# A change to a kernel

A Trainium2 kernel in Tile. Each change is traced through the code before it is run; then its result is given, and at the end why.

## The inputs

From the reference program:

~~~python
D_MODEL = 1024
BATCH = 1
SEQ = 256
DEPTH = 1
CHUNK = 64
GLA_HEADS = 4
GLA_DK = 64
GLA_DV = 128
GLA_GATE_RANK = 16
GLA_TAU = 16.0
ATT_HEADS = 8
ATT_DH = 64
IDX_HEADS = 8
IDX_DH = 32
TOPK_MAX = 256
Q_BLOCK = CHUNK
REL_BUCKETS = 32
REL_MAX_DIST = 128
N_GROUPS = 4
EXPERTS_PER_GROUP = 8
N_EXPERTS = N_GROUPS * EXPERTS_PER_GROUP
EXPERT_TOPK = 2
D_EXPERT = 128
EPS = 1e-6
GLA_QK_W = GLA_HEADS * GLA_DK
GLA_V_W = GLA_HEADS * GLA_DV
ATT_W = ATT_HEADS * ATT_DH
IDX_Q_W = IDX_HEADS * IDX_DH
SPLITS = (GLA_QK_W, GLA_QK_W, GLA_V_W, GLA_V_W, GLA_GATE_RANK, ATT_W, ATT_W, ATT_W, IDX_Q_W, IDX_DH, IDX_HEADS, D_MODEL, D_MODEL)
D_IN = 2 * GLA_QK_W + 2 * GLA_V_W + GLA_GATE_RANK + 3 * ATT_W + IDX_Q_W + IDX_DH + IDX_HEADS + 2 * D_MODEL
DEPTH_2 = 2
N_A_LAYERS = DEPTH_2 // 2
N_B_LAYERS = DEPTH_2 - N_A_LAYERS
D_FF = 2816
D_RNN = 1344
N_LRU_BLOCKS = 16
LRU_BLOCK = D_RNN // N_LRU_BLOCKS
CONV_WIDTH = 4
LRU_C = 8.0
N_HEADS = 16
HEAD_DIM = 64
Q_BLOCK_2 = 128
def setup_inputs(seed=0):
    out = dict(first_inputs(seed))
    for name, value in second_inputs(seed + 1).items():
        if name != "x":
            out[name + "_2"] = value
    return out
def setup_inputs(seed=0):
    import zlib
    import numpy as np
    out = dict(_drawn_inputs(seed))
    spreads = {}
    factors = {'g_gla': 4.161,
     'g_q': 8.0,
     'g_k': 8.0,
     'b_re': 8.0,
     'rg_b_a_2': 21.656,
     'rg_b_x_2': 8.0,
     'rel_bias': 3.267,
     'b_rg': 6.391,
     'ffn1_post_g_2': 2.727,
     'ffn2_post_g_2': 3.395,
     'kv_norm_g_2': 2.914}
    for name, (base, spread) in spreads.items():
        noise = np.random.default_rng([zlib.crc32(name.encode()), seed]).standard_normal(out[name].shape)
        drawn = base * np.exp(spread * noise) if base else spread * noise
        out[name] = jnp.asarray(drawn.astype(out[name].dtype))
    for name, factor in factors.items():
        out[name] = (out[name] * factor).astype(out[name].dtype)
    return out
~~~

## The kernel

This version passes the check below. Parts that the changes do not touch are left out, as marked.

~~~python
import math
from contextlib import ExitStack
import numpy as np
import concourse.bass as bass
import concourse.tile as tile
from concourse import mybir
F32 = mybir.dt.float32
FR = mybir.dt.float32r
I32 = mybir.dt.int32
ALU = mybir.AluOpType
AF = mybir.ActivationFunctionType
AX = mybir.AxisListType
PSUM = bass.MemoryType.PSUM
D = 1024
# ... lines 15 to 17 left out
RNN = 1344
RT = 11
RP = RT * 128
# ... lines 21 to 26 stand in the diff
NEG = -1.0e30
FILL = -3.0e38
MARK = -3.3e38
PAIRS = [(m, k) for m in range(RT) for k in range(RT)
# ... lines 31 to 37 left out
def _rows(w, r0, nk):
    return w[r0:r0 + 128 * nk].reshape(nk, 128, -1).transpose(1, 0, 2).reshape(128, -1)
def _rows4(w, c0):
    return w.reshape(4, 128, 1024)[:, :, c0:c0 + 512].transpose(1, 0, 2).reshape(128, -1)
def _bucket():
# ... lines 43 to 45 left out
    large = 8 + (np.log(nf / np.float32(8)) / np.float32(math.log(16)) * np.float32(8)).astype(np.int32)
    large = np.minimum(large, 15)
    return np.where(rel > 0, 16, 0) + np.where(n < 8, n, large)
def constants():
    p = np.arange(128)[:, None]
    c = np.arange(128)[None, :]
    parts = [
# ... lines 53 to 64 left out
    cst = np.ascontiguousarray(np.concatenate([np.asarray(a, np.float32) for a in parts], 1))
    oh = np.ascontiguousarray((np.arange(32)[:, None] == _bucket()[None, :]).astype(np.float32))
    return cst, oh, np.eye(128, dtype=np.float32)
C_ID, C_LT, C_TS, C_TI, C_CI, C_CA, C_AD, C_IO, C_ON, C_W4, C_W8, C_GO = (
# ... lines 69 to 71 left out
def pack(i):
# ... lines 73 to 97 left out
    def ffn(n, l):
        g, u, d = (i[f'{n}_w_{s}_2'][l] for s in ('gate', 'up', 'down'))
        for j in range(NJ):
            ch.append(_cols(g, 256 * j))
            ch.append(_cols(u, 256 * j))
            if 2 <= j < NJ + 2 - TAIL[n, l]:
                ch.append(_rows(d, 256 * (j - 2), 2))
        for j in range(NJ - TAIL[n, l], NJ):
            ch.append(_rows(d, 256 * j, 2))
    ffn('ffn1', 0)
# ... lines 108 to 114 stand in the diff
    wa, wx = i['rg_w_a_2'][0], i['rg_w_x_2'][0]
    for m, k in PAIRS:
        for s, ww in enumerate((wa, wx)):
# ... lines 118 to 121 left out
                m0, m1 = max(lo, m * 128), min(hi, m * 128 + 128)
                if k0 < k1 and m0 < m1:
                    t[k0 - k * 128:k1 - k * 128, m0 - m * 128:m1 - m * 128] = ww[b, k0 - lo:k1 - lo, m0 - lo:m1 - lo]
# ... lines 125 to 131 stand in the diff
        ch.append(_rows(ro, 256 * j, 2))
    ffn('ffn2', 0)
    kv = i['w_kv_2']
    for j in (4, 5, 6, 7, 0, 1, 2, 3):
        ch.append(_cols(kv, 256 * j))
    ffn('ffn1', 1)
# ... lines 138 to 141 left out
    ffn('ffn2', 1)
    cst, oh, idn = constants()
    def rt(v):
        v = v.reshape(-1, RNN)
        v = np.concatenate([v, z(v.shape[0], RP - RNN)], 1)
        return v.reshape(-1, RT, 128).transpose(2, 0, 1).reshape(128, -1)
# ... lines 148 to 151 left out
    out = {
        'ws': np.stack(ch),
        'cst': cst, 'oh': oh, 'idn': idn,
# ... lines 155 to 160 left out
        'x': i['x'].reshape(T, D),
    }
    return {k: np.ascontiguousarray(v) for k, v in out.items()}
def build(tc, A, out, dbg=None, stop=None, lookback=(5, 8, 8)):
    nc = tc.nc
    dbg = dbg or (lambda name, ap: None)
    with ExitStack() as ctx:
        _build(tc, nc, A, out, dbg, stop, lookback, ctx)
def _build(tc, nc, A, out, dbg, stop, wbufs, ctx):
    E = ctx.enter_context
    V, S, G, PE = nc.vector, nc.scalar, nc.gpsimd, nc.tensor
    cp = E(tc.tile_pool(name="cp", bufs=1))
    mm = E(tc.tile_pool(name="mm", bufs=2, space=PSUM))
    wr = E(tc.tile_pool(name="wr", bufs=wbufs[0]))
    wh = E(tc.tile_pool(name="wh", bufs=wbufs[1]))
    wl = E(tc.tile_pool(name="wl", bufs=wbufs[2]))
    sm = E(tc.tile_pool(name="sm", bufs=4))
    tp = E(tc.tile_pool(name="tp", bufs=3))
    gp = E(tc.tile_pool(name="gp", bufs=2))
    xp = E(tc.tile_pool(name="xp", bufs=1))
    dr = E(tc.tile_pool(name="dr", bufs=1, space=bass.MemoryType.DRAM))
    def pm(tag="A"):
        return mm.tile([128, 512], F32, name="ps" + tag)
    def wide(tag):
        return [pm(tag), pm(tag)]
    def half(tag="half"):
        return tp.tile([128, 512], F32, name=tag, bufs={"half": 3, "hA": 4, "hC": 4}[tag])
    def accs2():
        return [[pm("C"), pm("C")], [pm("D"), pm("D")]]
# ... lines 190 to 192 left out
    class Chunk:
        def __init__(self, nk, eng="AVAV", pool=None):
            src = A['ws'][ci[0]]
            ci[0] += 1
            self.per = nk // 2
            self.t = []
            for q in range(2):
                hi = (pool or wh).tile([128, 1024], FR, name="hi")
                lo = (pool or wl).tile([128, 1024], FR, name="lo")
                rq = wr.tile([128, 1024], F32, name="raw")
                nc.sync.dma_start(rq, src[:, q * 1024:q * 1024 + 1024])
                if eng[2 * q] == "A":
                    S.copy(hi, rq)
                else:
                    V.tensor_copy(hi, rq)
                (V if eng[2 * q + 1] == "V" else G).tensor_tensor(lo, rq, hi.bitcast(F32), op=ALU.subtract)
                self.t.append(tuple(z.rearrange("p (k n) -> p k n", k=self.per) for z in (hi, lo)))
        def at(self, k, c0, n):
            return tuple(z[:, k % self.per, c0:c0 + n] for z in self.t[k // self.per])
    class Plain:
        def __init__(self, hi, lo):
            self.t = (hi, lo)
        def at(self, k, c0, n):
            return tuple(z[:, k, c0:c0 + n] for z in self.t)
    def split(hi, lo, src):
        S.copy(hi, src)
        V.tensor_tensor(lo, src, hi.bitcast(F32), op=ALU.subtract)
# ... lines 220 to 230 left out
    def ix(w, *s):
        return tuple(q[s] for q in w)
    h = cp.tile([128, 2, D], F32, name="h")
    xr = A['x'].rearrange("(a p) d -> p a d", p=128)
    idt = cp.tile([128, 128], F32, name="idt")
    nc.sync.dma_start(h[:, 0], xr[:, 0])
    cst = cp.tile([128, A['cst'].shape[1]], F32, name="cst")
    mhalf = cp.tile([128, 8], F32, name="mhalf")
    V.memset(mhalf, -0.5)
    S.activation(sm.tile([128, 8], F32, name="m8"), mhalf, AF.Square)
    flip = cst[:, C_ID:C_ID + 128]
    ones = cst[:, C_ON:C_ON + 128]
    def gain(name):
        t = gp.tile([128, D], F32, name="g")
        nc.sync.dma_start(t, bcast_rows(A['bg'][BG.index(name):BG.index(name) + 1], D))
        return t
    def rsq(y, v, n):
        G.tensor_tensor(y, v, mhalf[:, 0:n], op=ALU.pow)
    def rstd(parts, mul=1.0, meanwhile=lambda j: None):
        ss = sm.tile([128, 2], F32, name="ss")
        v = sm.tile([128, 1], F32, name="v")
# ... lines 252 to 262 stand in the diff
    def transpose_split(src, dst, tt, k0, ptag="B"):
        p = pm(ptag)
# ... lines 265 to 267 left out
        s = (slice(None), slice(k0, k0 + 4), slice(tt * 128, tt * 128 + 128))
# ... lines 269 to 271 left out
    def pre_a(tt, gb, r=None):
        parts = []
        for hf in range(2):
            s = slice(hf * 512, hf * 512 + 512)
            o = half()
            V.tensor_tensor(o, h[:, tt, s], gb[:, s], op=ALU.mult)
            parts.append(o)
        r = r or hnorm(tt)
        V.tensor_scalar(parts[0], parts[0], r, None, op0=ALU.mult)
        S.activation(parts[1], parts[1], AF.Copy, scale=r)
        return parts, r
    def pre_b(tt, parts, dst, ptag="B"):
        for hf in range(2):
            transpose_split(parts[hf], dst, tt, hf * 4, ptag)
    def pre(tt, gb, dst):
        pre_b(tt, pre_a(tt, gb)[0], dst)
    def newx(n="x"):
        return xp.tile([128, 8, T], FR, name=n + "h"), xp.tile([128, 8, T], FR, name=n + "l")
    def ws(o, W, c0, x, nk=8):
        for k in range(nk):
            mm3(o, W.at(k, c0, 128), ix(x, slice(None), k), k == 0, k == nk - 1)
    def ts(o, x, tt, W, c0, n, nk=8):
        for k0 in range(0, nk, 4):
            for a, b in ((0, 0), (0, 1), (1, 0)):
                for k in range(k0, k0 + 4):
                    mmf(o, x[a][:, k, tt * 128:tt * 128 + 128], W.at(k, c0, n)[b], a + b + k == 0,
                        a == 1 and k == nk - 1)
    def kchunk(eng="AVAV"):
        return Chunk(8, eng)
    def attend_a(qT_, kT_, g4, qt, bias, op, add=None):
        nk = 128 * (qt + 1)
        ps = [pm("A").rearrange("p (a k) -> p a k", a=2) for _ in range(2)]
        for a in range(2):
            for pq in range(2):
                r0 = 64 * pq
                mmf(ps[pq][:, a, 0:nk], qT_[r0:r0 + 64, g4 * 2 + a, qt * 128:qt * 128 + 128],
                    kT_[r0:r0 + 64, g4 * 2 + a, 0:nk])
        out = []
        for pq in range(2):
            lg = half(("hA", "hC")[pq]).rearrange("p (a k) -> p a k", a=2)[:, :, 0:nk]
            mx = sm.tile([128, 2], F32, name="mx2")
            sr = sm.tile([128, 2], F32, name="sr2")
            for a in range(2):
                V.tensor_tensor_reduce(out=lg[:, a], in0=ps[pq][:, a, 0:nk], in1=bias(pq, a), scale=1.0, scalar=FILL,
                                       op0=op, op1=ALU.max, accum_out=mx[:, a:a + 1])
            if add is None:
                V.tensor_scalar(mx, mx, -1.0, None, op0=ALU.mult)
            else:
                V.tensor_tensor(mx, mx, add(pq), op=ALU.add)
                V.scalar_tensor_tensor(mx, mx, -1.0, add(pq), op0=ALU.mult, op1=ALU.add)
# ... lines 322 to 328 left out
    def attend_b(lgs, v, g4, qt, out_split, eye, tag="C"):
# ... lines 330 to 340 left out
        for a in range(2):
            for kt in range(qt + 1):
                for pq in range(2):
                    hh = g4 * 4 + 2 * a + pq
                    r0 = 64 * pq
# ... lines 346 to 354 left out
    gb = gain('g_mix')
    nc.sync.dma_start(idt, A['idn'])
    X = newx()
# ... lines 358 to 364 left out
    with ExitStack() as fctx:
# ... lines 366 to 381 left out
        def add_ts(nj, tag, done, eng="AVAP"):
# ... lines 383 to 486 left out
        for tt in range(2):
# ... lines 488 to 491 left out
        S.activation(e, e, AF.Exp, scale=-1.0)
        S.activation(e, e, AF.Ln, bias=ones[:, 0:1])
        V.scalar_tensor_tensor(ls, pz, 0.0, e, op0=ALU.min, op1=ALU.subtract)
        fill()
        wiT = []
        for tt in range(2):
# ... lines 498 to 511 left out
        for tt in range(2):
# ... lines 513 to 517 left out
        S.activation(e2, ps, AF.Exp, scale=1.0 / 16)
        S.activation(dec.rearrange("p a c -> p (a c)"), pd[:, 0:8], AF.Exp, scale=1.0 / 16)
        V.tensor_tensor(ka, kaps[0], e2, op=ALU.mult)
        mb, mneg = [], []
        for qt in range(2):
            nk = 128 * (qt + 1)
            sc = ft.tile([128, 256], F32, name="q", bufs=4)[:, 0:nk]
            for hp in range(4):
                p = pm("AB"[hp % 2]).rearrange("p (a k) -> p a k", a=2)
                for a in range(2):
                    hh = hp + 4 * a
                    r0 = 32 * hp
# ... lines 530 to 552 left out
        for c in (0, 2, 1, 3):
            r0 = 64 * (c % 2)
# ... lines 555 to 575 left out
        of = []
# ... lines 577 to 592 left out
        for tt in range(2):
# ... lines 594 to 624 left out
        def biases(qt, g4):
            nk = 128 * (qt + 1)
            bts = []
            for pq in range(2):
# ... lines 629 to 631 left out
                G.tensor_tensor(bt, bt, mb[qt].rearrange("p (o k) -> p o k", o=1).to_broadcast([128, 2, nk]),
                                op=ALU.add)
                bts.append(bt)
            return bts
        def at_a(i):
            bts = biases(*order[i])
            lgs[i] = attend_a(qT, kT, order[i][1], order[i][0], lambda pq, a: bts[pq][:, a], ALU.add)
# ... lines 639 to 653 left out
        def mixed(s, p):
            t, x0, x1 = flat(gbt, s), flat(mx[0], s), flat(mx[1], s)
            V.scalar_tensor_tensor(t, t, 1.0, p, op0=ALU.add, op1=ALU.mult)
            V.tensor_tensor(t, t, flat(prod, s), op=ALU.add)
            S.activation(x0, t, AF.Copy, scale=0.5)
            V.scalar_tensor_tensor(x1, t, 0.5, x0.bitcast(F32), op0=ALU.mult, op1=ALU.subtract)
# ... lines 660 to 665 left out
    with ExitStack() as mctx:
        ME = mctx.enter_context
        mp = ME(tc.tile_pool(name="mp", bufs=1))
        mt = ME(tc.tile_pool(name="mt", bufs=2))
        gb = gain('g_ffn')
        xs = (mp.tile([128, 2, D], FR, name="xsh"), mp.tile([128, 2, D], FR, name="xsl"))
        oh = mp.tile([128, 2, 4], F32, name="oh")
        wi = mp.tile([128, 2, 8], F32, name="wi")
        po = accs2()
        WO = [Chunk(2) for _ in range(4)]
        def w_out(tt, k0, k1):
            for nh in range(2):
                for k in range(k0, k1):
                    mm3(po[tt][nh], ix(mx, slice(None), k, slice(tt * 128, tt * 128 + 128)),
                        WO[k // 2].at(k % 2, nh * 512, 512), k == 0, k == 7)
                if k1 == 8:
                    s = slice(nh * 512, nh * 512 + 512)
                    V.tensor_tensor(h[:, tt, s], po[tt][nh], h[:, tt, s], op=ALU.add)
        def first_max(v, n, w0, o, mval):
            q = mt.tile([128, 8], F32, name="fq")
            qm = sm.tile([128, 1], F32, name="fm")
# ... lines 687 to 708 stand in the diff
            for k in range(8):
                mmf(p[:, 0:36], turned[k // 4][:, (k % 4) * 128:(k % 4) * 128 + 128], wrt[:, k], k == 0, k == 7)
# ... lines 711 to 723 stand in the diff
            V.tensor_scalar(ng, gm, -1.0, None, op0=ALU.mult)
            ex = mt.tile([128, 4], F32, name="ex")
            S.activation(ex, L[:, 0:4], AF.Exp, bias=ng, accum_out=gs)
            el = mt.tile([128, 8], F32, name="el")
            V.tensor_scalar(el, L[:, 4:12], oh[:, tt, 0:1], None, op0=ALU.mult)
            for g in range(1, 4):
                V.scalar_tensor_tensor(el, L[:, 4 + 8 * g:12 + 8 * g], oh[:, tt, g:g + 1], el, op0=ALU.mult, op1=ALU.add)
            o1 = mt.tile([128, 8], F32, name="o1")
            o2 = mt.tile([128, 8], F32, name="o2")
            first_max(el, 8, C_W8, o1, m1)
            V.scalar_tensor_tensor(el, o1, FILL, el, op0=ALU.mult, op1=ALU.add)
            first_max(el, 8, C_W8, o2, m2)
            e2 = col("e2")
            V.tensor_scalar(e2, m2, m1, None, op0=ALU.subtract)
            S.activation(e2, e2, AF.Exp)
            dn = col("dn")
            V.scalar_tensor_tensor(dn, e2, 1.0, gs, op0=ALU.add, op1=ALU.mult)
            V.reciprocal(dn, dn)
            V.scalar_tensor_tensor(o1, o2, e2, o1, op0=ALU.mult, op1=ALU.add)
            V.tensor_scalar(wi[:, tt], o1, dn, None, op0=ALU.mult)
        w_out(0, 0, 4)
        w_out(1, 0, 4)
# ... lines 746 to 753 stand in the diff
        rk = mp.tile([128, 2], F32, name="rk")
        for tt in range(2):
            p = pm()
            mmf(p[:, 0:4], ones, cst[:, C_GO:C_GO + 4], True, False)
            if tt:
# ... lines 759 to 772 stand in the diff
                for tt in range(2):
                    for q in range(2):
                        k0 = (part * 2 + k) * 128
                        mmf(p[:, k * 256:k * 256 + 256], xs[q][:, tt, k0:k0 + 128], sel[:, tt], tt + q == 0, tt + q == 2)
            s = slice(part * 2, part * 2 + 2)
            for g in range(2):
                split(xg[g][0][:, s], xg[g][1][:, s], p.rearrange("p (k g s) -> p g k s", k=2, g=2)[:, g])
        def weights_of(sel, g, pool=mt):
            cb = pool.tile([128, 8], F32, name="cb")
            p = pm("B")
            for tt in range(2):
                mmf(p[:, 0:8], sel[:, tt, g * 128:g * 128 + 128].bitcast(F32), wi[:, tt], tt == 0, tt == 1)
            V.tensor_copy(cb, p[:, 0:8])
            return cb
        def slots_of(sel, g, pool=mt):
            sT = pool.tile([128, 2, 128], FR, name="sT")
            p = pm("B")
            for tt in range(2):
                PE.transpose(p[:, tt * 128:tt * 128 + 128], sel[:, tt, g * 128:g * 128 + 128].bitcast(F32), idt)
            S.copy(sT, p[:, 0:256].rearrange("p (a t) -> p a t", a=2))
            return sT
        def gate(p, cb, e, pool=mt):
# ... lines 795 to 798 left out
        def turned_split(t, pool=mt):
            p = pm("B")
            PE.transpose(p[:, 0:128], t, idt)
            hd = (pool.tile([128, 128], FR, name="hdh"), pool.tile([128, 128], FR, name="hdl"))
            split(hd[0], hd[1], p[:, 0:128])
            return hd
        def halves(ya):
            yg = [tuple(half(n).bitcast(FR) for n in ("hA", "hC")) for _ in range(2)]
# ... lines 807 to 809 left out
        def scatter(yg, sT, tt, nh):
            s = slice(nh * 512, nh * 512 + 512)
            p = pm("B")
# ... lines 813 to 822 stand in the diff
        nmax = mp.tile([128, 1], F32, name="nmax")
        nint = mp.tile([128, 1], I32, name="nint")
        V.tensor_reduce(nmax, p[:, 0:4], axis=AX.X, op=ALU.max)
# ... lines 826 to 833 left out
        S.activation(e, e, AF.Exp, scale=-1.0)
        V.tensor_scalar(s_, e, 2.0, None, op0=ALU.add)
        V.reciprocal(s_, s_)
        V.tensor_tensor(s_, s_, e, op=ALU.mult)
        V.tensor_tensor(s2, s_, s_, op=ALU.mult)
        V.memset(po, 1.0 / 17)
        for q in (15, 13, 11, 9, 7, 5, 3, 1):
            V.tensor_tensor(po, po, s2, op=ALU.mult)
            V.tensor_scalar(po, po, 1.0 / q, None, op0=ALU.add)
        V.scalar_tensor_tensor(po, s_, 2.0, po, op0=ALU.mult, op1=ALU.mult)
        V.tensor_scalar(e, lam, -1.0, 0.0, op0=ALU.mult, op1=ALU.max)
        V.tensor_tensor(po, po, e, op=ALU.add)
# ... lines 846 to 848 left out
        def quarter_chunk(c, q):
            raw = half()
            nc.sync.dma_start(raw, A['ws'][c][:, q * 512:q * 512 + 512])
            w = tuple(half(n).bitcast(FR) for n in ("hA", "hC"))
            split(*w, raw)
            return w
        def overflow():
            many = nc.values_load(nint[0:1, 0:1], min_val=0, max_val=T)
            with tc.If(many > 128), ExitStack() as oc:
                ob = oc.enter_context(tc.tile_pool(name="ob", bufs=1))
                r_ = ob.tile([128, 2], F32, name="rk2")
                V.tensor_scalar(r_, rk, -128.0, None, op0=ALU.add)
                xg = tuple(mt.tile([128, 8, 128], FR, name=n, bufs=3) for n in ("xgh", "xgl"))
                sel = ob.tile([128, 2, 128], FR, name="osel")
                for g in range(4):
                    for tt in range(2):
                        V.tensor_scalar(sel[:, tt], cst[:, C_IO + g * 128:C_IO + g * 128 + 128], r_[:, tt:tt + 1], None,
                                        op0=ALU.is_equal)
                    for k in range(8):
                        p = pm("B")
                        for tt in range(2):
                            for q in range(2):
                                mmf(p[:, 0:128], xs[q][:, tt, k * 128:k * 128 + 128], sel[:, tt], tt + q == 0, tt + q == 2)
                        split(xg[0][:, k], xg[1][:, k], p[:, 0:128])
                    cb = weights_of(sel, 0, ob)
                    sT = slots_of(sel, 0, ob)
                    ya = [pm("C") for _ in range(2)]
                    for e in range(8):
                        c = c0 + (g * 4 + e // 2) * 3
                        p = pm()
                        for q in range(4):
                            w = quarter_chunk(c + 2 * (e % 2), q)
                            for k in range(2):
                                mm3(p[:, 0:256], ix(xg, slice(None), 2 * q + k),
                                    tuple(z[:, k * 256:k * 256 + 256] for z in w), q + k == 0, q + k == 4)
# ... lines 884 to 895 left out
        for g in range(4):
            if g == 2:
                sel, xgs = nsel, nxgs
            xg = xgs[g % 2]
            cb = weights_of(sel, g % 2)
            ya = [pm("CD"[g % 2]) for _ in range(2)]
            for e in range(8):
                if (g, e) == OVF:
                    overflow()
                GU = Chunk(8, "AVAP")
                if e % 2 == 0:
                    DW = Chunk(2, "AVAP")
                p = pm()
                for k in range(8):
                    if k == 4 and prev:
                        hd = turned_split(prev[3])
                    mm3(p[:, 0:256], ix(xg, slice(None), k), GU.at(k, 0, 256), k == 0, k == 7)
# ... lines 913 to 916 left out
                for task in later.pop((g, e), []):
                    task()
# ... lines 919 to 925 stand in the diff
                def put(i, ya=ya, sT=sT, yg=[]):
                    if not yg:
# ... lines 928 to 933 left out
        hd = tuple(half(n).bitcast(FR)[:, 0:T] for n in ("hA", "hC"))
        split(hd[0], hd[1], p[:, 0:T])
        yg = halves(ya)
        for tt in range(2):
            po = [pm("CA"[tt]) for _ in range(2)]
            for nh in range(2):
                for q in range(2):
                    mmf(po[nh], sT[:, tt], yg[nh][q], q == 0, False)
            for nh in range(2):
# ... lines 943 to 948 stand in the diff
        return
    def postnorm(accs, tt, gq, scaled):
        t = []
        def gained(hf):
            t.append(half())
            V.tensor_tensor(t[hf], accs[hf], gq[:, hf * 512:hf * 512 + 512], op=ALU.mult)
        r = rstd(accs, 4.0 if scaled else 1.0, gained)
        for hf in range(2):
            s = slice(hf * 512, hf * 512 + 512)
            V.scalar_tensor_tensor(h[:, tt, s], t[hf], r, h[:, tt, s], op0=ALU.mult, op1=ALU.add)
    pend = []
# ... lines 960 to 978 stand in the diff
    def ts_b(t, tt, dst):
        p = pm("B")
        for k in range(4):
            PE.transpose(p[:, k * 128:k * 128 + 128], t[:, k * 128:k * 128 + 128], idt)
        dst(tt, p)
# ... lines 984 to 1007 stand in the diff
            hs = {}
            tail = TAIL[n, l]
            def dn(j, tts=(0, 1)):
                if dw[j] is None:
                    dw[j] = Chunk(2, pool=wd if nd and j < NJ - 2 else None)
                for tt in tts:
# ... lines 1014 to 1026 stand in the diff
                hs[j, tt] = t
            def gu_b(j, tt):
                p = pm("B")
                for f in range(2):
                    PE.transpose(p[:, f * 128:f * 128 + 128], hs[j, tt][:, f * 128:f * 128 + 128], idt)
                s = (slice(None), slice(None), slice(tt * 128, tt * 128 + 128))
                split(hid[j][0][s], hid[j][1][s], p[:, 0:256].rearrange("p (f t) -> p f t", f=2))
            def gu_ws(j):
                W2 = (kchunk(), kchunk())
                newhid(j)
                ps = []
                for W, tg in zip(W2, "AB"):
                    p = pm(tg)
                    for m in range(2):
                        ws(p[:, m * T:m * T + T], W, m * 128, X)
                    ps.append(p)
                    if j == 2 and tg == "A":
                        gu_b(1, 1)
                t = hp.tile([128, 512], F32, name="hs")
# ... lines 1046 to 1052 stand in the diff
            gu_a(1, 1)
            gu_b(0, 1)
            for j in range(2, NJ):
# ... lines 1056 to 1060 left out
            postnorm(accs[0], 0, gq, True)
            for j in range(NJ - tail, NJ):
                dn(j, (1,))
            pend.append(lambda: postnorm(accs[1], 1, gq, True))
    def out_proj(xT, nt, gq):
        accs = accs2()
        nj = (nt + 1) // 2
        Ws = [None] * nj
        def part(j, tt):
            if Ws[j] is None:
                Ws[j] = Chunk(2)
            for f in range(2):
                k = 2 * j + f
                if k >= nt:
                    continue
# ... lines 1076 to 1086 stand in the diff
    def lru(l):
        with ExitStack() as c2:
            cw = par[:, 0:44].rearrange("p (k i) -> p k i", k=4)
            cb = par[:, 44:55]
            gb, gq = gain(f'mix_pre_g_2{l}'), gain(f'mix_post_g_2{l}')
            X = newx()
            lt = c2.enter_context(tc.tile_pool(name="lt", bufs=50))
            def tile_(dt=F32):
                return lt.tile([128, T], dt, name="t")
            rec, rs, ge, aa, th, sq = ([None] * RT for _ in range(6))
# ... lines 1097 to 1103 stand in the diff
                for f in range(4):
                    (S.copy if f % 2 else V.tensor_copy)(raw[4 * c + f][:, tt * 128:tt * 128 + 128],
                                                         p[:, f * 128:f * 128 + 128])
            ta, tb = turned(gb, X, put, "AVAP")
# ... lines 1108 to 1111 left out
            for i in (0, 1, 2, 3, 8, 4, 5, 6, 7, 9, 10):
                if i < 8:
                    p = raw[i]
                else:
                    W, c0 = intile(i)
                    p = pm("AB"[i % 2])
                    ws(p[:, 0:T], W, c0, X)
                r = rec[i] = tile_()
                S.activation(r, p[:, 0:T], AF.Identity, bias=cb[:, i:i + 1], scale=cw[:, 3, i:i + 1])
                for k in range(3):
                    sh = 3 - k
                    V.scalar_tensor_tensor(r[:, sh:T], p[:, 0:T - sh], cw[:, k, i:i + 1], r[:, sh:T],
                                           op0=ALU.mult, op1=ALU.add)
                rs[i] = (tile_(FR), tile_(FR))
# ... lines 1126 to 1129 left out
            def gate_in(m):
                j = (m + 1) // 2
                if m % 2 or m == 0:
# ... lines 1133 to 1139 stand in the diff
            for m in range(RT):
                p = pm("AB"[m % 2])
                prs = [pr for pr in PAIRS if pr[0] == m]
                n0 = n
                for s in range(2):
# ... lines 1145 to 1151 stand in the diff
                ti = half("hA").rearrange("p (s t) -> p s t", s=2)
                for s in range(2):
                    S.activation(ti[:, s], p[:, s * T:s * T + T], AF.Tanh, bias=bh[:, s * 11 + m:s * 11 + m + 1],
                                 scale=0.5)
                aa[m], th[m] = tile_(), tile_()
                S.activation(aa[m], ti[:, 0], AF.Exp, bias=nsp[:, 0, m:m + 1], scale=nsp[:, 0, m:m + 1])
                last = S.activation(th[m], ti[:, 0], AF.Tanh, bias=nsp[:, 1, m:m + 1], scale=nsp[:, 1, m:m + 1])
                V.scalar_tensor_tensor(rec[m], ti[:, 1], 1.0, rec[m], op0=ALU.add, op1=ALU.mult)
                V.scalar_tensor_tensor(rec[m], aa[m], 1.0, rec[m], op0=ALU.add, op1=ALU.mult)
            def after(a, b):
                tc.add_manual_dep(b.ins, a.ins.name,
                                  mybir.DependencyInfo(mybir.DependencyClass.NoSync, mybir.DependencyReason.DATA),
                                  reason="one activation table at a time")
            for m in range(RT):
                q = S.activation(th[m], th[m], AF.Sqrt, scale=0.25)
                after(last, q)
                lastq = q
                V.tensor_tensor(th[m], th[m], rec[m], op=ALU.mult)
# ... lines 1170 to 1176 stand in the diff
                j = (m + 1) // 2
                g_ = half("hC")
# ... lines 1179 to 1181 left out
                for i in ([0] if m == 0 else [m - 1, m]):
                    o = (i + 1) % 2 * T
                    G.tensor_tensor(rec[i], rec[i], g_[:, o:o + T], op=ALU.mult)
# ... lines 1185 to 1191 stand in the diff
        return
    lru(0)
# ... lines 1194 to 1197 left out
    ffn('ffn2', 0)
    with ExitStack() as actx:
        kp = actx.enter_context(tc.tile_pool(name="kp", bufs=1))
        K_ = kp.tile([128, 8, T], F32, name="K")
        Vv = kp.tile([128, 2, D], F32, name="Vv")
        bf = kp.tile([16, 1], F32, name="bf")
        nc.scalar.dma_start(bf, bass.AP(tensor=A['bs'].tensor, offset=A['bs'].offset + 36, ap=[[1, 16], [1, 1]]))
        cq = kp.tile([128, 2, 16], F32, name="cq")
        cT = kp.tile([16, T], F32, name="cT")
        d3 = dr.tile([16, T], F32, name="d3")
        xk = ExitStack()
# ... lines 1209 to 1223 stand in the diff
            V.tensor_copy(t, r_)
            rkv.append(t)
        vproj(0, 1)
        vproj(1, 1)
        p = pm()[0:16, 0:T]
        ws_f = Plain(wfh, wfl)
        for k in range(8):
            mm3(p, ws_f.at(k, 0, 16), ix(X, slice(None), k), k == 0, k == 7)
        z = kp.tile([16, T], F32, name="fz")
        e = kp.tile([16, T], F32, name="fe")
        S.activation(e, p, AF.Abs, bias=bf)
        S.activation(e, e, AF.Exp, scale=-1.0)
        S.activation(e, e, AF.Ln, bias=ones[0:16, 0:1])
        V.tensor_scalar(z, p, bf, 0.0, op0=ALU.add, op1=ALU.min)
        V.tensor_tensor(e, z, e, op=ALU.subtract)
        V.memset(z, 1.0)
        V.tensor_tensor_scan(cT, z, e, 0.0, op0=ALU.mult, op1=ALU.add)
        nc.gpsimd.dma_start(d3, cT)
        p = pm()
        for tt in range(2):
            PE.transpose(p[:, tt * 16:tt * 16 + 16], cT[:, tt * 128:tt * 128 + 128], idt[0:16, 0:16])
        V.tensor_copy(cq.rearrange("p a b -> p (a b)"), p[:, 0:32])
        for j in range(4):
            W = kchunk()
            p = pm("AB"[j % 2])
            for m in range(2):
                ws(p[:, m * T:m * T + T], W, m * 128, X)
            S.copy(K_[:, 2 * j:2 * j + 2].rearrange("p a t -> p (a t)"), p)
        xk.close()
        ffn('ffn1', 1, r=rkv, nd=0)
        with ExitStack() as c2:
            ap_ = c2.enter_context(tc.tile_pool(name="ap", bufs=1))
            at = c2.enter_context(tc.tile_pool(name="at", bufs=2))
            gb, gq = gain('mix_pre_g_21'), gain('mix_post_g_21')
            X = newx()
            qT = ap_.tile([128, 8, T], F32, name="aq")
            def put(c, tt, p):
                S.copy(qT[:, 4 * c:4 * c + 4, tt * 128:tt * 128 + 128], p.rearrange("p (k t) -> p k t", k=4))
            ta, tb = turned(gb, X, put, scale=0.125)
            tb(1, 0)
            oT = (ap_.tile([128, 8, T], FR, name="oh"), ap_.tile([128, 8, T], FR, name="ol"))
            cm = cst[:, C_CA:C_CA + 128].rearrange("p (o k) -> p o k", o=1).to_broadcast([128, 4, 128])
            accs = accs2()
            WO = [None] * 4
            def heads(hg, qt):
# ... lines 1269 to 1272 left out
                G.tensor_tensor(ck[:, :, nk - 128:nk], ck[:, :, nk - 128:nk], cm, op=ALU.add)
                def c_of(pq):
                    return cq[:, qt, hg * 4 + pq:hg * 4 + 4:2]
                lgs = attend_a(qT, K_, hg, qt, lambda pq, a: ck[:, a * 2 + pq], ALU.subtract, c_of)
                return lgs, Vv, hg, qt, oT, idt, "D"
            def w_o(j, tt):
                if WO[j] is None:
                    WO[j] = Chunk(2)
# ... lines 1281 to 1307 left out
    for tt in range(2):
        nc.sync.dma_start(orr[:, tt], h[:, tt])
def kernel(**inputs):
# ... lines 1311 to 1314 left out
    A = {k[3:-5]: nc.dram_tensor(k, v.shape, mybir.dt.from_np(v.dtype), kind="ExternalInput").ap()
# ... lines 1316 to 1321 left out
~~~

## The check

Each version is built for the chip and then run in the instruction-level simulator with its race detector on. The run must end, and the outputs must be finite and agree with the reference within bounds. A version can fail by a data race, a semaphore race, a deadlock, NaN or inf, wrong values, a read of memory that it has not written, or a refusal by the build. The simulator fills memory that was never written with NaN and refuses most reads of bytes that still belong to an earlier tile. Tile gives a tile its slot at its first write; tiles of one tag take their slots in the order in which the code first writes them, while other ready work may be reordered; a deadlock over slots is found when the kernel is built.

## Change 1, to the kernel above

~~~diff
--- before.py
+++ after.py
@@ -21,6 +21,7 @@
 BLK = 84
 FA = (2, 2)
 OVF = (2, 0)
+GE = 2
 FB = (3, 0, 1, 0)
 TAIL = {('ffn1', 0): 4, ('ffn2', 0): 4, ('ffn1', 1): 3, ('ffn2', 1): 4}
 EPS = 1e-6
@@ -108,7 +109,7 @@
     rw = i['rg_w_in_2'][0]
     pad = z(1024, RP - RNN)
     rg = np.concatenate([rw[:, RNN:], pad, rw[:, :RNN], pad], 1)
-    for j in range(6):
+    for j in range(6 + GE):
         ch.append(_cols(rg, 256 * j))
     lw = z(4, 128, 16, 128)
     n = 0
@@ -125,7 +126,7 @@
             lw[n // 16, :, n % 16] = t
             n += 1
     ch += [lw[j].reshape(128, 2048) for j in range(4)]
-    for j in range(6, 11):
+    for j in range(6 + GE, 11):
         ch.append(_cols(rg, 256 * j))
     ro = np.concatenate([i['rg_w_out_2'][0], z(1536 - RNN, 1024)], 0)
     for j in range(6):
@@ -252,11 +253,9 @@
         y = sm.tile([128, 1], F32, name="y")
         for j, p_ in enumerate(parts):
             junk = tp.tile([128, 512], F32, name="junk", bufs=1)
-            S.activation(junk, p_, AF.Square, accum_out=ss[:, j:j + 1])
-            if j == 0:
-                V.tensor_scalar(v, ss[:, 0:1], mul / D, mul * EPS, op0=ALU.mult, op1=ALU.add)
-            else:
-                V.scalar_tensor_tensor(v, ss[:, 1:2], mul / D, v, op0=ALU.mult, op1=ALU.add)
+            S.activation(junk, p_, AF.Square, scale=math.sqrt(mul / D), accum_out=ss[:, j:j + 1])
+            if j:
+                V.tensor_scalar(v, ss[:, 0:1], ss[:, 1:2], mul * EPS, op0=ALU.add, op1=ALU.add)
                 rsq(y, v, 1)
             meanwhile(j)
         return y
@@ -687,22 +686,22 @@
             V.tensor_reduce(mval, v, axis=AX.X, op=ALU.max)
             V.scalar_tensor_tensor(q[:, 0:n], v, mval, cst[:, w0:w0 + n], op0=ALU.is_equal, op1=ALU.mult)
             V.tensor_reduce(qm, q[:, 0:n], axis=AX.X, op=ALU.max)
-            V.tensor_scalar(o, q[:, 0:n], qm, None, op0=ALU.is_equal)
+            return V.tensor_scalar(o, q[:, 0:n], qm, None, op0=ALU.is_equal)
         def col(nm):
             return sm.tile([128, 1], F32, name=nm)
         def route(tt):
             parts, turned = [], []
             for hf in range(2):
                 s = slice(hf * 512, hf * 512 + 512)
-                o = half()
-                V.tensor_tensor(o, h[:, tt, s], gb[:, s], op=ALU.mult)
+                o = half("hC")
+                gained = V.tensor_tensor(o, h[:, tt, s], gb[:, s], op=ALU.mult)
                 parts.append(o)
             for hf in range(2):
                 p = pm("B")
                 for k in range(4):
                     PE.transpose(p[:, k * 128:k * 128 + 128], parts[hf][:, k * 128:k * 128 + 128], idt)
                 t = half("hA")
-                S.copy(t, p)
+                copied = S.copy(t, p)
                 turned.append(t)
             r = hnorm(tt)
             p = pm()
@@ -711,13 +710,16 @@
             L = mt.tile([128, 36], F32, name="L")
             V.scalar_tensor_tensor(L, p[:, 0:36], r, bs[:, 0:36], op0=ALU.mult, op1=ALU.add)
             gm = col("gm")
-            first_max(L[:, 0:4], 4, C_W4, oh[:, tt], gm)
-            for hf in range(2):
-                s = slice(hf * 512, hf * 512 + 512)
-                S.activation(xs[0][:, tt, s], parts[hf], AF.Copy, scale=r)
-                V.scalar_tensor_tensor(xs[1][:, tt, s], parts[hf], r, xs[0][:, tt, s].bitcast(F32),
-                                       op0=ALU.mult, op1=ALU.subtract)
-            return L, gm
+            chosen = first_max(L[:, 0:4], 4, C_W4, oh[:, tt], gm)
+            def scaled(held):
+                for hf in range(2):
+                    s = slice(hf * 512, hf * 512 + 512)
+                    with tc.issue_after(copied.ins):
+                        S.activation(xs[0][:, tt, s], parts[hf], AF.Copy, scale=r)
+                    with tc.issue_after(held.ins):
+                        V.scalar_tensor_tensor(xs[1][:, tt, s], parts[hf], r, xs[0][:, tt, s].bitcast(F32),
+                                               op0=ALU.mult, op1=ALU.subtract)
+            return L, gm, scaled, gained, chosen
         def weigh(tt, L, gm):
             gs, m1, m2 = col("gs"), col("m1"), col("m2")
             ng = col("ng")
@@ -746,8 +748,9 @@
         w_out(0, 4, 8)
         r0 = route(0)
         w_out(1, 4, 8)
-        weigh(0, *r0)
         r1 = route(1)
+        r0[2](r1[3])
+        r1[2](r1[4])
         for tt in range(2):
             dbg(f'h1_{tt}', h[:, tt])
         dbg('oh', oh)
@@ -759,14 +762,14 @@
                 mmf(p[:, 0:4], ones, oh[:, 0], False, False)
             mmf(p[:, 0:4], cst[:, C_TS:C_TS + 128], oh[:, tt], False, True)
             t4 = mt.tile([128, 4], F32, name="t4")
-            V.tensor_tensor(t4, p[:, 0:4], oh[:, tt], op=ALU.mult)
-            V.tensor_reduce(rk[:, tt:tt + 1], t4, axis=AX.X, op=ALU.add)
+            V.tensor_tensor_reduce(out=t4, in0=p[:, 0:4], in1=oh[:, tt], scale=1.0, scalar=0.0, op0=ALU.mult,
+                                   op1=ALU.add, accum_out=rk[:, tt:tt + 1])
         def choose(g0):
             sel = mt.tile([128, 2, 256], FR, name="sel")
             for tt in range(2):
-                V.tensor_scalar(sel[:, tt], cst[:, C_IO + g0 * 128:C_IO + g0 * 128 + 256], rk[:, tt:tt + 1], None,
-                                op0=ALU.is_equal)
-            return sel, [tuple(mt.tile([128, 8, 128], FR, name=n, bufs=3) for n in ("xgh", "xgl")) for _ in range(2)]
+                picked = V.tensor_scalar(sel[:, tt], cst[:, C_IO + g0 * 128:C_IO + g0 * 128 + 256], rk[:, tt:tt + 1],
+                                         None, op0=ALU.is_equal)
+            return sel, picked, [tuple(mt.tile([128, 8, 128], FR, name=n, bufs=3) for n in ("xgh", "xgl")) for _ in range(2)]
         def gather(sel, xg, part):
             p = pm("B")
             for k in range(2):
@@ -813,10 +816,12 @@
             for q in range(2):
                 mmf(p, sT[:, tt], yg[nh][q], q == 0, q == 1)
             V.tensor_tensor(h[:, tt, s], p, h[:, tt, s], op=ALU.add)
-        sel, xgs = choose(0)
+        sel, picked, xgs = choose(0)
         for part in range(4):
             gather(sel, xgs, part)
-        weigh(1, *r1)
+        with tc.issue_after(picked.ins):
+            weigh(0, *r0[:2])
+            weigh(1, *r1[:2])
         p = pm()
         for tt in range(2):
             mmf(p[:, 0:4], ones, oh[:, tt], tt == 0, tt == 1)
@@ -919,7 +924,7 @@
                 if e == 1:
                     sT = slots_of(sel, g % 2)
                 if g == 1 and e == 2:
-                    nsel, nxgs = choose(2)
+                    nsel, _, nxgs = choose(2)
                     for part in range(4):
                         later.setdefault((1, 3 + part), []).append(lambda part=part: gather(nsel, nxgs, part))
             if g < 3:
@@ -943,6 +948,9 @@
                 mm3(po[nh], ix(hd, slice(None), slice(tt * 128, tt * 128 + 128)), DW.at(1, nh * 512, 512), False, True)
                 s = slice(nh * 512, nh * 512 + 512)
                 V.tensor_tensor(h[:, tt, s], po[nh], h[:, tt, s], op=ALU.add)
+            if tt == 0:
+                gb1 = gain('ffn1_pre_g_20')
+                early = pre_a(0, gb1)
     for tt in range(2):
         dbg(f'h2_{tt}', h[:, tt])
     if stop == 'moe':
@@ -960,19 +968,22 @@
     def flush():
         while pend:
             pend.pop()()
-    def begin(gb, X, one, two, r=(None, None)):
-        p0, r0 = pre_a(0, gb, r[0])
+    def begin(gb, X, one, two, r=(None, None), early=None):
+        p0, r0 = early or pre_a(0, gb, r[0])
         pre_b(0, p0, X)
         flush()
         one()
         p1, r1 = pre_a(1, gb, r[1])
-        two()
-        pre_b(1, p1, X)
+        two(lambda: pre_b(1, p1, X))
         return r0, r1
-    def ts_a(Ws, X, tt, scale=1.0, tag="A"):
-        p = pm(tag)
+    def ts2(p, Ws, X, tt, mid=None):
         for q in range(2):
             ts(p[:, q * 256:q * 256 + 256], X, tt, Ws[q], 0, 256)
+            if q == 0 and mid:
+                mid()
+    def ts_a(Ws, X, tt, scale=1.0, tag="A", mid=None):
+        p = pm(tag)
+        ts2(p, Ws, X, tt, mid)
         t = half("hA")
         S.activation(t, p, AF.Copy, scale=scale)
         return t
@@ -984,24 +995,25 @@
     def turned(gb, X, put, eng="AVAV", scale=1.0):
         Ws = [[], []]
         t = {}
-        def a(c, tt, tag="A"):
+        def a(c, tt, tag="A", mid=None):
             if not Ws[c]:
                 Ws[c].extend([kchunk(eng), kchunk(eng)])
-            t[c, tt] = ts_a(Ws[c], X, tt, scale, tag)
+            t[c, tt] = ts_a(Ws[c], X, tt, scale, tag, mid)
         def b(c, tt):
             ts_b(t[c, tt], tt, lambda tt, p: put(c, tt, p))
-        begin(gb, X, lambda: a(0, 0), lambda: a(1, 0))
+        begin(gb, X, lambda: a(0, 0), lambda mid: a(1, 0, mid=mid))
         b(0, 0)
         return a, b
     def down_pair(accs, tt, hid, DW, first, last):
         for f, nh in (((0, 0), (1, 0), (0, 1), (1, 1)) if last else ((0, 0), (0, 1), (1, 0), (1, 1))):
             mm3(accs[tt][nh], ix(hid, slice(None), f, slice(tt * 128, tt * 128 + 128)),
                 DW.at(f, nh * 512, 512), first and f == 0, last and f == 1)
-    def ffn(n, l, r=(None, None), nd=4):
+    def ffn(n, l, r=(None, None), nd=4, gb=None, early=None):
         with ExitStack() as c2:
             hp = c2.enter_context(tc.tile_pool(name="hp", bufs=2))
             wd = c2.enter_context(tc.tile_pool(name="wd", bufs=nd or 1))
-            gb, gq = gain(f'{n}_pre_g_2{l}'), gain(f'{n}_post_g_2{l}')
+            gb = gb or gain(f'{n}_pre_g_2{l}')
+            gq = gain(f'{n}_post_g_2{l}')
             X = newx()
             accs = accs2()
             hid, dw, gu = [None] * NJ, [None] * NJ, [None] * NJ
@@ -1014,13 +1026,12 @@
                     down_pair(accs, tt, hid[j], dw[j], j == 0, j == NJ - 1)
             def newhid(j):
                 hid[j] = (hp.tile([128, 2, T], FR, name="hh", bufs=4), hp.tile([128, 2, T], FR, name="hl", bufs=4))
-            def gu_a(j, tt):
+            def gu_a(j, tt, mid=None):
                 if gu[j] is None:
                     gu[j] = (kchunk(), kchunk())
                     newhid(j)
                 p = pm()
-                for q in range(2):
-                    ts(p[:, q * 256:q * 256 + 256], X, tt, gu[j][q], 0, 256)
+                ts2(p, gu[j], X, tt, mid)
                 t = hp.tile([128, 256], F32, name="hs")
                 S.activation(t, p[:, 0:256], AF.Silu)
                 V.tensor_tensor(t, t, p[:, 256:512], op=ALU.mult)
@@ -1046,7 +1057,7 @@
                 S.activation(t, ps[0], AF.Silu)
                 V.tensor_tensor(t, t, ps[1], op=ALU.mult)
                 split(hid[j][0], hid[j][1], t.rearrange("p (a t) -> p a t", a=2))
-            begin(gb, X, lambda: gu_a(0, 0), lambda: gu_a(1, 0), r)
+            begin(gb, X, lambda: gu_a(0, 0), lambda mid: gu_a(1, 0, mid), r, early)
             gu_b(0, 0)
             gu_a(0, 1)
             gu_b(1, 0)
@@ -1076,11 +1087,11 @@
                 for nh in range(2):
                     mm3(accs[tt][nh], xT(k, slice(tt * 128, tt * 128 + 128)),
                         Ws[j].at(f, nh * 512, 512), k == 0, k == nt - 1)
-        for j in range(nj - 3):
+        for j in range(nj - 4):
             part(j, 0)
             part(j, 1)
         for tt in range(2):
-            for j in range(nj - 3, nj):
+            for j in range(nj - 4, nj):
                 part(j, tt)
         postnorm(accs[0], 0, gq, False)
         pend.append(lambda: postnorm(accs[1], 1, gq, False))
@@ -1097,7 +1108,7 @@
             cur = [None, -1]
             def intile(i):
                 if cur[1] != i // 2:
-                    cur[0], cur[1] = kchunk("AVAP" if i < RT else "VVVP"), i // 2
+                    cur[0], cur[1] = kchunk("AVAP" if i < RT else "VPVP"), i // 2
                 return cur[0], (i % 2) * 128
             raw = [tile_() for _ in range(8)]
             def put(c, tt, p):
@@ -1133,7 +1144,8 @@
                     banks[j] = pm("CDCDAB"[j])
                 W, c0 = intile(RT + m)
                 ws(banks[j][:, (m + 1) % 2 * T:(m + 1) % 2 * T + T], W, c0, X)
-            gate_in(0)
+            for m in range(2 * GE + 1):
+                gate_in(m)
             lw = [None] * 4
             n = 0
             last = None
@@ -1145,7 +1157,7 @@
                     for q, (_, k) in enumerate(prs):
                         nn = n0 + 2 * q + s
                         if lw[nn // 16] is None:
-                            lw[nn // 16] = Chunk(16, "VPVP")
+                            lw[nn // 16] = Chunk(16, "APAP")
                         mm3(p[:, s * T:s * T + T], lw[nn // 16].at(nn % 16, 0, 128), rs[k],
                             q == 0, q == len(prs) - 1)
                 n = n0 + 2 * len(prs)
@@ -1170,7 +1182,7 @@
                 V.tensor_tensor_scan(rec[m], aa[m], th[m], 0.0, op0=ALU.mult, op1=ALU.add)
                 dbg(f'lru{m}', rec[m])
             for m in range(RT):
-                if m:
+                if m > 2 * GE:
                     gate_in(m)
                 if m % 2 and m < RT - 1:
                     continue
@@ -1185,7 +1197,7 @@
                     rs[i] = (tile_(FR), tile_(FR))
                     split(rs[i][0], rs[i][1], rec[i])
             out_proj(lambda k, sl: ix(rs[k], slice(None), sl), RT, gq)
-    ffn('ffn1', 0)
+    ffn('ffn1', 0, gb=gb1, early=early)
     if stop == 'ffn':
         flush()
     if stop == 'ffn':
@@ -1209,15 +1221,14 @@
         xkp = xk.enter_context(tc.tile_pool(name="xk", bufs=1))
         gb = gain('kv_norm_g_2')
         X = (xkp.tile([128, 8, T], FR, name="kxh"), xkp.tile([128, 8, T], FR, name="kxl"))
-        def vproj(c, tt):
+        def vproj(c, tt, mid=None):
             if not Ws[c]:
                 Ws[c].extend([kchunk(), kchunk()])
             p = pm("AB"[c])
-            for q in range(2):
-                ts(p[:, q * 256:q * 256 + 256], X, tt, Ws[c][q], 0, 256)
+            ts2(p, Ws[c], X, tt, mid)
             S.copy(Vv[:, tt, c * 512:c * 512 + 512], p)
         Ws = [[], []]
-        rk_ = begin(gb, X, lambda: vproj(0, 0), lambda: vproj(1, 0))
+        rk_ = begin(gb, X, lambda: vproj(0, 0), lambda mid: vproj(1, 0, mid))
         rkv = []
         for r_ in rk_:
             t = kp.tile([128, 1], F32, name=f"rkv{len(rkv)}")
~~~

### Trace

1. Hunks in order.
- `GE = 2` is a new constant, and `pack` places `rg` chunks 0..7 before the four `lw` chunks and 8..10 after.
- `rstd` folds mul/D into the Square scale.
- `first_max` returns its last instruction. `route` moves `parts` to tag `hC` and returns `scaled`, `gained` and `chosen`. `weigh(0)` moves behind `choose`/`gather`, to just before `weigh(1)`.
- `rk` comes from one `tensor_tensor_reduce`, and `choose` returns three values.
- The MoE tail computes `gb1` and `early`. `begin` passes `mid` to `two`; `ts2`, `ts_a`, `turned`, `gu_a` and `vproj` follow.
- `out_proj` defers `nj - 4`; `lru` runs gates 0..4 early; conversion engine strings change.

2. Stream order. `ci` advances once per `Chunk`, so code order must equal `pack` order. `rg` has 2*1408 = 2816 columns, 11 chunks. Recurrent tiles up to i=10 end in chunk 5. `gate_in(0)` asks for `intile(11)`: 11//2 = 5, offset 128, the current chunk. m=1,2 give 12,13, chunk 6; m=3,4 give 14,15, chunk 7. Then come four `lw`, then m=5 gives 16, chunk 8, and m=10 gives 21, chunk 10. Pack gives 0..7, lw, 8..10. The two agree.

3. Gate banks. Do early gates exhaust PSUM? Four tags with two slots each make eight banks. j=(m+1)//2: m=0 takes C, m=1,2 take D, m=3,4 take C. That is two C and one D. The `lru` main loop takes `"AB"[m % 2]` only. Earlier D tiles are `accs[1]` of ffn1, read by the postnorm that `begin` flushes before. Later m=5,6 take the second D, 7,8 take A, 9,10 take B. `if m > 2 * GE` skips exactly 0..4, so no gate runs twice and `banks[1]` is complete when m=2 reads it. In a shared bank the second half's group starts after the first half's has ended; the Trainium skill (PSUM) says the start flag clears bits and not data. Closed.

4. Weight slots. `out_proj` with nt=11 has nj=6: j=0,1 run through both row tiles, and 2..5 stay for both. Four chunks times two tiles is 8 `hi` and 8 `lo`; `lookback=(5, 8, 8)` gives 8 each. Does the eighth tile wait on something later? It waits on chunks 0,1 or the last gate chunk, whose readers all stand earlier. tt=1 then frees 2..5, needing no fresh slot. Exactly full, no cycle. Five `raw` slots free at conversion.

5. `rstd`. Square(sqrt(mul/D)*x) summed is mul/D times the sum of squares. j=1 forms ss0+ss1+mul*EPS, then `rsq`. Both columns of `ss` are written before this read. A [128,1] pointer plus an immediate is legal on Vector. The value is the same up to rounding.

6. `route`. Tag `hC` has 4 slots; route(0) takes two and route(1) two, held until `scaled`. Both `scaled` calls come before any `halves` or `hd` asks for `hC`. Can the added edges form a cycle? `r0[2](r1[3])` holds tile 0's Vector subtractions behind route(1)'s last `gained` multiply. That multiply needs h, gb and an `hC` slot, the fourth, so it needs no release of route(0)'s parts. `r1[2](r1[4])` holds behind `chosen`, which depends on L and not on xs. The Scalar edge points to that tile's own `copied`, already traced. The closure keeps r (`y`, 4 slots, two in use) and its own `parts`. `xs` is complete in code before `gather` reads it.

7. `weigh` later. L has 2 `mt` slots and both are live, with no third L. `gm` has 4 slots. `picked` depends on `rk`, `oh` and `cst`, none of them written by `weigh`, so its Vector queueing has no cycle. `wi` is first read in `weights_of`, after both calls. The operands `*r0[:2]` are L and gm. Both `choose` callers unpack three values.

8. `rk`. The reduce reads one PSUM input and one SBUF input, which the Trainium skill (PSUM) allows, since only a second PSUM input fails. Starting at 0.0 with add over four products gives the old sum; counts up to 256 are exact in fp32. `attend_a` uses the same operand form with FILL as the start for max, so `scalar` is the seed.

9. `early`. Is h[:,0] final there? The call stands after both nh additions for tt=0, and the remaining trip writes h[:,1]. The name `'ffn1_pre_g_20'` is what ffn('ffn1', 0) would build. `gp` has 2 slots: g_ffn's last reader is `route`, so gb1 and then gq fit, and gb1 lives until `pre_a(1)`. Tag `half` has 3 slots, two held; the printed tail uses hA and hC, and `tp` outlives `mctx`. `early` unpacks as parts, r, matching `pre_a`'s return.

10. `mid`. After q=0 of tt=0 it transposes row tile 1 into X[..., 128:256], while q=1 reads X[..., 0:128]: disjoint. In ffn and `turned`, p is tag A and the transposes are tag B. In `vproj(1, 0, mid)` p is itself B: one slot is p, and the two transpose tiles share the other. Does the second one wait for p? Slots come from a free pool, and the first transpose tile's slot frees once its `split` copies have read it, which needs nothing from q=1. p's first group is closed, and the q=1 group starts in p's own bank. Closed. All three `begin` callers now pass a `two` that takes one argument, and `mid` is always invoked, so tile 1 of X is written before gu_a(0, 1), a(0, 1) or vproj(0, 1).

11. Engines. "APAP" sends lw copies to Scalar and subtractions to GpSimd, all SBUF to SBUF. "VPVP" is the same sort. The Scalar copy is filler in every table set, so the Tanh/Exp to Sqrt grouping keeps its meaning.

12. Weighing. No new SBUF tag is added, and indices, slots and stream order agree at first, middle and last trips. The riskiest new access is the weight pool at exactly eight of eight in `out_proj`, closed by its tt=1 loop reusing `Ws[j]`; next is the B-tagged `vproj` with `mid`, closed by its separate free slot. Lines left out, among them 1108–1111 and 928–933, leave some doubt. The forecast is a pass.

Verdict before the run: it passes the check (chance of passing: 85 in 100).

### Result

The version passed the check.

## Why change 1 passed

A near version deadlocked:

~~~text
DeadlockException: Deadlock detected!
Tile g_7736 (needed by I-7737, InstDMACopy from kernel.py::245) is waiting for a slot of tag 'g' (without tag= or offset=, a tile's tag is its name) of pool 'gp' (bufs=2); all of that tag's slots are held by g_2377, g_7697.
Tile half_2582 (needed by I-2583, InstTensorTensor from kernel.py::696) is waiting for a slot of tag 'half' (without tag= or offset=, a tile's tag is its name) of pool 'tp' (bufs=3); all of that tag's slots are held by half_2509, half_2511, half_2580.
[cut]
~~~

From that version to this one (the hunks that bear on the fault; 13 others are left out):

~~~diff
--- before.py
+++ after.py
@@ -693,5 +694,5 @@
             for hf in range(2):
                 s = slice(hf * 512, hf * 512 + 512)
-                o = half()
+                o = half("hC")
                 gained = V.tensor_tensor(o, h[:, tt, s], gb[:, s], op=ALU.mult)
                 parts.append(o)
~~~

The riskiest place is the float32 staging in `route`. Both calls now run before either `scaled`, so four `parts` tiles are live at once. `r0[2](r1[3])` also queues tile 0's Vector subtractions, the last readers of its `parts`, behind `route(1)`'s last `gained` multiply, through `with tc.issue_after(held.ins)`. That multiply must therefore get the fourth slot without any release.

`o = half("hC")` supplies it: the dict in `half` gives `"hC": 4`, against `"half": 3`.

The near version wrote `o = half()`. Its message says half_2582, needed by an InstTensorTensor, waits on tag 'half' with bufs=3, all held by half_2509, half_2511 and half_2580. Those are likely `route(0)`'s two parts and `route(1)`'s first, with half_2582 the second. The multiply waits for a slot, and the release waits for the multiply.

The waiting g_7736, behind g_2377 and g_7697, is likely a consequence: the `g_ffn` gain stays held because that multiply never runs, and `gb1` has the other slot.

The deciding rule comes from the message and the code: a tag has only its `bufs` slots, and the added edge forbids an early release. The near version gave no program, so nothing reached a chip.

The trace in hindsight. The forecast was right. Step 6 decided it: it counted two `hC` slots for each `route`, four in all, and saw that the `gained` multiply, behind which tile 0's subtractions are held, needs the fourth, "so it needs no release of route(0)'s parts". The near run shows the cycle that three slots give.

Step 12 ranked the weight pool "at exactly eight of eight" as riskiest, while the near run broke on the parts' tag.

Step 10's `split` copies inside `transpose_split` and step 6's `y` behind `hnorm` rest on left-out lines. The pass settles, for the simulator, the doubts over slots and stream order.

To carry over. When an added ordering edge puts the last reader of one iteration's tiles behind a write in the next iteration, count all tiles of that tag live up to that write and compare with the tag's own `bufs`.
